# A change to a kernel

A Trainium2 kernel in raw Bass. Each change is traced through the code before it is run; then its result is given, and at the end why.

## The inputs

From the reference program:

~~~python
D_MODEL = 1024
BATCH = 1
SEQ = 1024
DEPTH = 1
N_MIXERS = 2
N_SB_LAYERS = (DEPTH + N_MIXERS - 1) // N_MIXERS
N_NSA_LAYERS = DEPTH // N_MIXERS
N_HEADS = 16
HEAD_DIM = 64
MIX_WIDTH = N_HEADS * HEAD_DIM
N_KV_HEADS = 4
GROUP = N_HEADS // N_KV_HEADS
SB_IN = 3 * MIX_WIDTH
NSA_IN = MIX_WIDTH + 6 * N_KV_HEADS * HEAD_DIM + 3 * N_HEADS
D_FF = ((8 * D_MODEL + 2) // 3 + 255) // 256 * 256
PLE_DIM = 256
Q_BLOCK = 128
REL_BUCKETS = 32
REL_MAX_DIST = 128
CMP_LEN = 32
CMP_STRIDE = 16
CMP_HIDDEN = 256
SEL_LEN = 64
SEL_TOPK = 16
WINDOW = 512
FORCED_SCORE = 100.0
EPS = 1e-6
_first_inputs = first_inputs
_narrow_inputs = first_inputs
EXPAND = 2
D_INNER = EXPAND * D_MODEL
D_CONV = D_INNER // 2
D_RET = D_INNER - D_CONV
RET_HEADS = 4
RET_QK_DIM = 256
RET_V_DIM = D_RET // RET_HEADS
CONV_WIDTH = 31
CHUNK = 128
ROPE_BASE = 10000.0
NORM_EPS = 1e-6
N_IN = 3 * D_CONV + 2 * RET_HEADS * RET_QK_DIM + 2 * D_RET
_first_inputs_2 = second_inputs
CHUNK_3 = 64
def setup_inputs(seed=0):
    out = dict(first_inputs(seed))
    for name, value in second_inputs(seed + 1).items():
        if name != "x":
            out[name + "_2"] = value
    for name, value in third_inputs(seed + 2).items():
        if name != "x":
            out[name + "_3"] = value
    return out
def setup_inputs(seed=0):
    import zlib
    import numpy as np
    out = dict(_drawn_inputs(seed))
    spreads = {}
    factors = {'conv_b_3': 2.71, 'ple_norm_w_3': 4.004}
    for name, (base, spread) in spreads.items():
        noise = np.random.default_rng([zlib.crc32(name.encode()), seed]).standard_normal(out[name].shape)
        drawn = base * np.exp(spread * noise) if base else spread * noise
        out[name] = __import__('jax').numpy.asarray(drawn.astype(out[name].dtype))
    for name, factor in factors.items():
        out[name] = (out[name] * factor).astype(out[name].dtype)
    return out
~~~

## The kernel

This version passes the check below. Parts that the changes do not touch are left out, as marked.

~~~python
from contextlib import ExitStack
import numpy as np
import concourse.bass as bass
from concourse import mybir
P = 128
D = 1024
KT = D // P
T = 1024
HALF = T // 2
F32 = mybir.dt.float32
F32R = mybir.dt.float32r
ACT = mybir.ActivationFunctionType
# ... lines 13 to 19 left out
EXP_AND_LN = 6
CONV_TAPS = 31
RET_HEADS, RET_DIM = 4, 256
CHUNKS = T // P
# ... lines 24 to 28 left out
S5_PAIRS = S5_GROUPS // 2
# ... lines 30 to 32 left out
SSD_HEADS, SSD_P, SSD_GROUPS, SSD_N = 16, 64, 4, 128
SSD_TAPS = 4
XBC_FIRST = 6
PHASES = [
    ("attn", 1, 4 * PAIRS, 128),
# ... lines 38 to 45 stand in the diff
PANEL0, UNIT0 = {}, {}
_p = _u = 0
for _name, _n, _dp, _du in PHASES:
    PANEL0[_name], UNIT0[_name] = _p, _u
# ... lines 50 to 58 left out
ATTN_COST = {"q": 4, "k": 4, "v": 4, "out": 1, "half": 0.5}
PAIR_LAG = 2
FIRST_FREED = [3, 4]
def pair_unit(m, th, paired=True):
# ... lines 63 to 66 left out
def attention_order():
# ... lines 68 to 83 left out
    for j, (within, names) in ATTN_FILL.items():
        keys = [key for name in names for key in project(name)]
        total, done, slot = sum(ATTN_COST[k] for k, _, _ in keys), 0, 0
        for s in range(16):
            fills[8 * j + s // 2, s % 2] = []
        for key in keys:
            slot = min(int(done * 2 * within / total), 2 * within - 1)
# ... lines 91 to 103 left out
TURN_UNIT, TURN_PANEL, TURN_FREED = {}, {}, []
# ... lines 105 to 108 left out
TAPS_STEP = 4
# ... lines 110 to 115 stand in the diff
    "ffn_first": [2, 4, 6, 8],
# ... lines 117 to 119 left out
    "ret": RET_FREED,
# ... lines 121 to 127 stand in the diff
    ("norm_mix", 8), ("norm_ffn", 8), ("norm_ple", 8), ("final_norm", 8),
# ... lines 129 to 139 left out
MATS = ["ones", "ident", "after", "upto", "masked"]
# ... lines 141 to 146 left out
for _i, (_name, _n) in enumerate(NORMS):
# ... lines 148 to 165 left out
def units(name, i=None):
    return Count(i, UNITS[name], UNIT0[name])
def panels(name, i=None):
    return Count(i, PANELS[name], PANEL0[name])
def build(nc, ins, out, last=None):
# ... lines 171 to 174 left out
    ctx = ExitStack()
    with ctx:
        sems = {}
        def S(name):
            if name not in sems:
                sems[name] = ctx.enter_context(nc.semaphore(name))
            return sems[name]
        def sb(name, shape, dt=F32, stack=ctx):
# ... lines 183 to 189 stand in the diff
        raw = sb("raw", [P, 2, KT, P])
        wh = sb("wh", [P, 2, KT, P], F32R)
        wl = sb("wl", [P, 2, KT, P], F32R)
# ... lines 193 to 197 left out
        with ExitStack() as st:
            identr = sb("identr", [P, P], F32R, st)
            maskr = sb("maskr", [P, P], F32R, st)
        dt = sb("dt", [P, CHUNKS, SSD_HEADS])
        da = sb("da", [P, CHUNKS, SSD_HEADS])
# ... lines 203 to 206 left out
        dtmp = sb("dtmp", [P, CHUNKS, SSD_HEADS])
        expA = sb("expA", [P, SSD_HEADS])
# ... lines 209 to 212 left out
        dec = sb("dec", [P, 3, CHUNKS, SSD_HEADS])
        s5c = sb("s5c", [P, 12, S5_PAIRS])
        s5p = sb("s5p", [P, 2, S5_TAU + 1, S5_PAIRS])
        M = {name: mats[:, i, :] for i, name in enumerate(MATS)}
        def col(name, i, n=1):
            return cols[:, COLS[name][0] + i:COLS[name][0] + i + n]
# ... lines 219 to 283 left out
        with ExitStack() as st:
            spill = sb("spill", [P, 2, T], F32, st)
            xc = sb("xc", [P, 2, T + SSD_TAPS - 1], F32, st)
# ... lines 287 to 292 stand in the diff
            b0 = sb("b0", [P, 2, 4, S5_H], F32, st)
# ... lines 294 to 297 left out
        with ExitStack() as st:
# ... lines 299 to 302 left out
            xd = sb("xd", [P, D], F32, st)
# ... lines 304 to 309 stand in the diff
            yd = sb("yd", [P, D], F32, st)
            gz = sb("gz", [P, D], F32, st)
            sq2 = sb("sq2", [P, D], F32, st)
        with ExitStack() as st:
# ... lines 314 to 324 left out
        spills = dram("spills", [3 * KT + 16, P, T])
        y_spill = dram("y_spill", [D, S5_TAU, S5_BLOCKS])
        h_spill = dram("h_spill", [P, KT, T])
# ... lines 328 to 333 left out
        for th, i in ret_steps:
# ... lines 335 to 352 left out
        def width(g):
# ... lines 354 to 360 left out
        def xbc_unit(e):
            return units("xbc_first") + 2 * e if e < XBC_FIRST else units("xbc") + 2 * (e - XBC_FIRST)
        def xbc_panel(e):
            return panels("xbc_first") + e if e < XBC_FIRST else panels("xbc") + (e - XBC_FIRST)
# ... lines 365 to 374 left out
        def evicted(eng, unit):
            eng.wait_ge(S(f"bank_free{unit.b % 2}"), unit.half(1))
        def produced(eng, unit):
            eng.wait_ge(S("unit_done"), unit.value(1))
        def all_evicted(eng, name):
            for b in range(2):
                eng.wait_ge(S(f"bank_free{b}"), (UNIT0[name] + TURNS[name] * UNITS[name]) // 2)
        @block.sync
        def _(sp):
            for s in range(2):
                sp.dma_start(raw[:, s].rearrange("p k n -> p (k n)"), wstream[s]).then_inc(S(f"panel_in{s}"), 16)
            def stream(first, last):
                with sp.Fori(first // 2, last // 2) as i:
                    for s in range(2):
                        sp.wait_ge(S("panel_split"), i * 2 + s - 1)
                        sp.dma_start(raw[:, s].rearrange("p k n -> p (k n)"), wstream[i * 2 + s]).then_inc(
                            S(f"panel_in{s}"), 16)
            def stream_one(q):
                sp.wait_ge(S("panel_split"), q - 1)
                sp.dma_start(raw[:, q % 2].rearrange("p k n -> p (k n)"), wstream[q]).then_inc(
# ... lines 395 to 397 left out
            else:
                q0 = PANEL0["s5_u"] + 4
                stream(2, q0)
                sp.wait_ge(S("norm_low"), SPLIT0["second_final"] + 2 * KT)
# ... lines 402 to 406 left out
                for q in range(q0, q1 + 6):
                    if q == q1:
                        for m in range(2):
                            sp.wait_ge(S(f"spilled{m}"), 4 * 16)
                    for tau in {q1: [0], q1 + 1: [1, 2], q1 + 2: [3, 4], q1 + 3: [5, 6], q1 + 4: [7]}.get(q, []):
# ... lines 412 to 429 stand in the diff
        def _(pool):
            nc.gpsimd.memset(eps[:, :], EPS).then_inc(S("eps"), 1)
            def split(panel, freed):
                slot = panel.b % 2
                pool.wait_ge(S(f"panel_in{slot}"), panel.half(1) * 16)
                if freed is not None:
                    pool.wait_ge(S("unit_done"), freed.value())
                nc.gpsimd.tensor_copy(wh[:, slot], raw[:, slot]).then_inc(S("panel_high"), 1)
                pool.wait_ge(S("panel_high"), panel.value(1))
# ... lines 439 to 475 left out
        def _(pe):
            def mm3(o, lh, ll, rh, rl, start, stop):
                nc.tensor.matmul(o, lh, rh, start=start, stop=False)
                nc.tensor.matmul(o, lh, rl, start=False, stop=False)
                return nc.tensor.matmul(o, ll, rh, start=False, stop=stop)
            def bank_free(unit):
                if unit.i is not None or unit.b >= 2:
                    pe.wait_ge(S(f"bank_free{unit.b % 2}"), unit.half())
            def split_done(panel):
                pe.wait_ge(S("panel_split"), panel.value(1))
            def tile(unit, slot, slabs, rhs, between=None, split=None):
                for th in range(2):
# ... lines 488 to 496 left out
                    mm.then_inc(S("unit_done"), 1)
            def tile_x(unit, panel, high=xh, low=xl, between=None, split=None):
                split_done(panel)
                tile(unit, panel.b % 2, range(KT), [(high[:, k, :], low[:, k, :]) for k in range(KT)], between, split)
            def first_pair(unit, panel, norm):
                split_done(panel + 1)
                slots = [(panel.b + m) % 2 for m in range(2)]
                for th in range(2):
                    t = slice(th * HALF, (th + 1) * HALF)
                    for step in range(KT + PAIR_LAG):
                        if step < KT:
                            pe.wait_ge(S("norm_low"), SPLIT0[norm] + th * KT + step + 1)
                        for m in range(2):
                            k = step - PAIR_LAG * m
                            if not 0 <= k < KT:
                                continue
                            if k == 0:
                                bank_free(unit + pair_unit(m, th))
                            mm = mm3(banks[m][:, :], wh[:, slots[m], k, :], wl[:, slots[m], k, :], xh[:, k, t],
# ... lines 516 to 532 stand in the diff
                    pe.wait_ge(S("w1_ready"), n)
                for c in range(2):
                    for p in range(4):
                        mm = nc.tensor.transpose(banks[2 + c][:, p * P:(p + 1) * P], pb[:, c, p, :, :], M["ident"])
# ... lines 537 to 568 left out
            def s5_outputs(n):
                pe.wait_ge(S("pc_ready"), n + 1)
                if n:
                    pe.wait_ge(S("s5_added"), n)
                else:
                    pe.wait_ge(S("s5_stored"), KT)
                for q in range(8):
                    rows = slice(q % 2 * S5_N, (q % 2 + 1) * S5_N)
                    for c in range(2):
                        mm = nc.tensor.matmul(banks[4 + q % 2][:, q // 2 * P + 1:(q // 2 + 1) * P],
                                              pb[rows, c, q // 2, :, :], s5[rows, c, 4 * n + q // 2, 0:S5_BLOCKS - 1],
                                              start=c == 0, stop=c == 1, skip_group_check=True)
                mm.then_inc(S("s5_carried"), 1)
            def norm_sum(name, k):
# ... lines 583 to 586 left out
                ones = M["ones"][:, 0:1]
# ... lines 588 to 634 left out
            def attn_project(key):
                kind, i, u = key
                unit, panel = a_unit(key), a_panel(key)
# ... lines 638 to 654 left out
                else:
# ... lines 656 to 661 left out
                    for m, s in enumerate(of):
                        slot = (panel.b + n // 4) % 2 if kind == "out" else panel.b % 2
# ... lines 664 to 717 left out
                mm.then_inc(S("value_done"), 1)
# ... lines 719 to 725 stand in the diff
                turn_weights(g, 0)
# ... lines 727 to 738 left out
            if "ffn_first" in run:
# ... lines 740 to 750 left out
                with pe.Fori(0, TURNS["ffn"]) as i:
                    unit, panel = units("ffn", i), panels("ffn", i)
# ... lines 753 to 782 left out
            def gate(name, split, norm):
                for p in range(KT):
                    tile_x(units(name) + 2 * p, panels(name) + p, split=split if p == 0 else None,
                           between=(lambda: norm_sum(norm, p - 2)) if p >= 2 else None)
# ... lines 787 to 800 left out
            def ret_v(hd, half):
                unit, panel = ret_unit("v", hd), ret_panel("v", hd)
# ... lines 803 to 852 left out
                        mm = nc.tensor.matmul(banks[2 + th][:, :], M["ones"], ot[:, m, th * HALF:(th + 1) * HALF],
                                              start=m == 0, stop=m == 1)
# ... lines 855 to 860 left out
                        mm = nc.tensor.matmul(banks[4][:, c:c + 1], qr[:, m, c * P:(c + 1) * P], M["ones"][:, 0:1],
                                              start=m == 0 and c == 0, stop=m == 1, skip_group_check=True)
# ... lines 863 to 878 left out
            def hidden_and_out(name, high, low, sem, norm, in_high=xh, in_low=xl, split=None):
                for kind, i in TURN_ORDER:
                    unit, panel = turn_unit(name, kind, i), panels(name) + TURN_PANEL[kind, i]
# ... lines 882 to 894 left out
                    nc.tensor.matmul(banks[2 + th][:, :], M["ones"], acc[:, th * HALF:(th + 1) * HALF],
                                     start=True, stop=True).then_inc(S("mean_sum"), 1)
# ... lines 897 to 904 left out
            if "s5_u" in run:
                plain("s5_u", "second_final", paired=True)
# ... lines 907 to 931 stand in the diff
                    mm = nc.tensor.transpose(banks[q // 4][:, q % 4 * P:(q % 4 + 1) * P], f[:, c % 2, q, :], M["ident"])
# ... lines 933 to 937 left out
                    mm = nc.tensor.transpose(banks[6][:, q * P:(q + 1) * P], f[:, c % 2, 8 + q, :], M["ident"])
# ... lines 939 to 944 left out
            def ssd_decays(c):
                pe.wait_ge(S("mt_ready"), c + 1)
                for q in range(4):
# ... lines 948 to 951 left out
                    nc.tensor.matmul(banks[seg_banks[q]][:, :], M["after"],
                                     mt[:, 4 * q:4 * q + 4, :].rearrange("p h t -> p (h t)"),
                                     start=True, stop=True).then_inc(S("seg_done"), 1)
# ... lines 955 to 989 left out
            def ssd_spread(c):
                pe.wait_ge(S("rs_inv"), c + 1)
                for g in range(SSD_GROUPS):
                    mm = nc.tensor.matmul(banks[1][:, g * P:(g + 1) * P], rv[:, 1, g:g + 1].broadcast_to([P, P]),
# ... lines 994 to 1000 stand in the diff
                ssd_decays(0)
                ssd_turn_b(0)
                for c in range(CHUNKS):
# ... lines 1004 to 1017 left out
                pe.wait_ge(S("ssd_low"), CHUNKS)
# ... lines 1019 to 1026 left out
        def _(act):
            A = nc.scalar.activation
            def load_functions(table_set):
                act.add_instruction(mybir.InstLoadActFuncSet(
                    name=nc.get_next_instruction_name(), act_func_set_id=table_set, engine=act.engine,
                    ins=[], outs=[]))
# ... lines 1033 to 1072 left out
            def attn_take(key):
# ... lines 1074 to 1076 left out
                if kind == "q":
# ... lines 1078 to 1081 left out
                    A(qT[:, i % 2, u * HALF:(u + 1) * HALF], banks[b][:, :], ACT.Copy, scale=HEAD_DIM ** -0.5
                      ).then_inc(S(f"bank_free{b}"), 1)
                else:
# ... lines 1085 to 1087 left out
                    A(vtok[:, i % 2, 2 * u:2 * u + 2, :], banks[u % 2][:, :].rearrange("p (c n) -> p c n", n=2 * P),
                      ACT.Copy).then_inc(S(f"bank_free{u % 2}"), 1)
# ... lines 1090 to 1095 left out
            for m in range(2):
                A(cf[:, :, m], col("c_2", 0, KT), ACT.Silu).then_inc(S("c_ready"), 1)
# ... lines 1098 to 1104 stand in the diff
                norm_square("mix", k)
            norm_root("mix")
# ... lines 1107 to 1120 left out
            def take_turned(g, c):
# ... lines 1122 to 1126 left out
                for a in range(2):
                    n = parts_before(g, c) + a
                    act.wait_ge(S("at_full"), n + 1)
                    A(at_[:, a, c * HALF:c * HALF + w], banks[6 + n % 2][:, :w], ACT.Copy).then_inc(S("at_ready"), 1)
# ... lines 1131 to 1133 left out
            A(s5c[:, 3, :], s5c[:, 2, :], ACT.Exp).then_inc(S("s5_act"), 1)
# ... lines 1135 to 1358 left out
            def spill_tile(unit, m, th, u, func, permuted):
                produced(act, unit + u)
                bank = (unit + u).b % 2
# ... lines 1362 to 1366 left out
                A(o, b, func).then_inc(S(f"bank_free{bank}"), 1)
            def spill_tiles(name, first, func, permuted=False, paired=False):
                for i in turns(act, 4):
# ... lines 1370 to 1375 left out
                    for m in range(2):
                        before = first // 2 + n if isinstance(n, int) else n + first // 2
                        if not (isinstance(n, int) and before == 0):
                            act.wait_ge(S(f"spilled{m}"), before * 16)
                        if not together:
                            for th in range(2):
                                spill_tile(unit, m, th, 2 * m + th, func, permuted)
# ... lines 1383 to 1394 stand in the diff
                        act.wait_ge(S("w3_in"), n * 128)
# ... lines 1396 to 1402 left out
                    else:
                        act.wait_ge(S("zeroed"), 2)
# ... lines 1405 to 1407 left out
                    for c in range(2):
                        mm = A(w1[:, n % 2, c], banks[2 + c][:, :].rearrange("p (q n) -> p q n", n=P), ACT.Copy)
                    mm.then_inc(S("w1_ready"), 1)
# ... lines 1411 to 1417 stand in the diff
                    mm.then_inc(S("s5_stored"), 1)
# ... lines 1419 to 1424 left out
                def silu(e):
                    act.wait_ge(S("xo_ready"), e + 1)
                    A(spill[:, e % 2, :], spill[:, e % 2, :], ACT.Silu).then_inc(S("xs_ready"), 1)
                    act.wait_ge(S("xs_ready"), e + 1)
# ... lines 1429 to 1434 stand in the diff
                    for th in range(2):
# ... lines 1436 to 1447 stand in the diff
                    for th in range(2):
                        produced(act, unit + th)
                        A(spill[:, m, th * HALF:(th + 1) * HALF], banks[th][:, :], ACT.Silu
                          ).then_inc(S(f"bank_free{th}"), 1)
                        if th == 0 and p < KT:
                            s5_kernel(p)
                    for th in range(2):
                        evicted(act, unit + th)
# ... lines 1456 to 1485 stand in the diff
                    act.wait_ge(S("yd_ready"), c)
                    act.wait_ge(S("xe_ready"), c)
                for q in range(2):
                    mm = A(xt[:, q * 512:(q + 1) * 512], banks[q][:, :], ACT.Copy)
                mm.then_inc(S("xt_ready"), 1)
# ... lines 1491 to 1496 stand in the diff
                    act.wait_ge(S("seg_done"), 4 * c + q + 1)
                    A(lt[:, 4 * q:4 * q + 4, :], banks[seg_banks[q]][:, :].rearrange("p (h t) -> p h t", t=P),
                      ACT.Exp).then_inc(S("lt_ready"), 1)
            def ssd_take_b(c):
# ... lines 1501 to 1503 left out
                A(bt[:, :], banks[6][:, :], ACT.Copy).then_inc(S("bt_ready"), 1)
# ... lines 1505 to 1515 left out
            def ssd_high(c):
                act.wait_ge(S("gn_ready"), c + 1)
# ... lines 1518 to 1526 stand in the diff
                    if c:
                        ssd_high(c - 1)
                    if c + 1 < CHUNKS:
# ... lines 1530 to 1538 left out
            if "glu" in run:
                act.wait_ge(S("ssd_low"), CHUNKS)
# ... lines 1541 to 1545 left out
                for k in range(KT):
# ... lines 1547 to 1555 left out
                    A(y5h[:, k, :], yg[:, k % 2, :], ACT.Copy).then_inc(S("yg_high"), 1)
# ... lines 1557 to 1594 left out
        def _(dve):
            V = nc.vector
            steps_done = 0
            def link(ins):
                nonlocal steps_done
                steps_done += 1
                ins.then_inc(S("vector_step"), 1)
                dve.wait_ge(S("vector_step"), steps_done)
# ... lines 1603 to 1631 left out
            def norm_split(name, gain, mode="split", src=h, taken={}):
                hn, n0 = nb["hn"], SPLIT0[name]
                spread = 2 * INV0[name]
                def scale(i):
# ... lines 1636 to 1972 left out
                        V.tensor_tensor(pt[:, s % 2, c0:c0 + P], banks[4 + s % 2][:, c0:c0 + P], M["upto"], ALU.mult
                                        ).then_inc(S("p_diag"), 1)
# ... lines 1975 to 2055 left out
            if "s5_u" in run:
# ... lines 2057 to 2088 left out
                def s5_product(n):
                    if n:
                        dve.wait_ge(S("s5_carried"), n)
                    complex_product(link, (pb[:, 0], pb[:, 1]), over_tau([bc[:, n, 2], bc[:, n, 3]]), powers(n, 1),
                                    tmp5, conj=True, last=S("pc_ready"))
                def s5_add(n):
                    dve.wait_ge(S("s5_carried"), n + 1)
                    for par in range(2):
                        y = u5[:, 8 * n + par:8 * n + 8:2, 1:]
# ... lines 2098 to 2109 stand in the diff
                    link(TT(new[:, 0], new[:, 0], t2[:, 1], ALU.subtract))
# ... lines 2111 to 2121 stand in the diff
                while m < S5_RUN:
                    last_ = [s5q[:, c, :, m - 1:m].broadcast_to([P, S5_PAIRS, m]) for c in range(2)]
                    tmp = [t[:, 0:S5_PAIRS * m].rearrange("p (q j) -> p q j", j=m) for t in flat5]
                    complex_product(link, [s5q[:, c, :, m:2 * m] for c in range(2)],
                                    [s5q[:, c, :, 0:m] for c in range(2)], last_, tmp)
                    m *= 2
                dve.wait_ge(S("bc_in"), 16)
# ... lines 2129 to 2146 stand in the diff
                for n in range(KT):
                    if n + 1 < KT:
                        s5_kernel(n + 1)
                    if n:
# ... lines 2151 to 2156 stand in the diff
                    next_run(g)
                for e in range(XBC_FIRST, 16):
                    xbc_taps(e)
                    if e < XBC_FIRST + 2:
                        for g in range(2):
                            next_run(4 + 2 * (e - XBC_FIRST) + g)
                    if e in S5_ADD_AFTER:
# ... lines 2164 to 2183 stand in the diff
                return t[:, 8 * q:8 * q + 8].unsqueeze(2).broadcast_to([P, 8, SSD_P])
# ... lines 2185 to 2215 left out
            def ssd_output(c):
# ... lines 2217 to 2229 left out
                V.tensor_tensor(ys[:, :], ys[:, :], yd[:, :], ALU.add).then_inc(S("ys_ready"), 1)
            def ssd_state(c):
# ... lines 2232 to 2235 left out
                for q in range(2):
                    y = state[:, q * 512:(q + 1) * 512]
                    mm = V.tensor_tensor(y, y, banks[6 + q][:, :], ALU.add)
                mm.then_inc(S("state_ready"), 1)
            gz8 = gz[:, :].rearrange("p (k t) -> p k t", t=P)
# ... lines 2241 to 2246 stand in the diff
                    mm = V.tensor_tensor(gz[:, q * 512:(q + 1) * 512], zf[:, c % 2, 4 * q:4 * q + 4, :].rearrange(
# ... lines 2248 to 2263 left out
            def ssd_low(c):
                t = slice(c * P, (c + 1) * P)
                dve.wait_ge(S("ssd_high"), c + 1)
                V.tensor_tensor(xl[:, :, t], gz8, xh[:, :, t].bitcast(F32), ALU.subtract).then_inc(S("ssd_low"), 1)
            if "ssd_out" in run:
# ... lines 2269 to 2276 left out
                for c in range(CHUNKS):
# ... lines 2278 to 2291 left out
                    if c + 1 < CHUNKS:
                        ssd_decay_x(c + 1)
                        ssd_direct(c + 1)
# ... lines 2295 to 2301 stand in the diff
                        produced(dve, units("ssd_out") + (2 * k + th))
                        TT(h[:, k, t], banks[th][:, :], h[:, k, t], ALU.add).then_inc(S(f"bank_free{th}"), 1)
# ... lines 2304 to 2343 left out
def lay_out(a):
    def tiles(w):
        k, n = w.shape
        return w.reshape(k // P, P, n // P, P).transpose(2, 1, 0, 3)
# ... lines 2348 to 2356 left out
    stream = []
# ... lines 2358 to 2380 left out
    for kind, hd in RET_ORDER:
        parts = {"qk": (3, 4), "v": (5,), "out": ()}[kind]
        stream += [w2[part * KT + 2 * hd + m] for part in parts for m in range(2)]
        if kind == "out":
            stream += list(o2[4 + hd])
    pw = tiles(a["conv_pw_2"][0])
    for kind, c in TURN_ORDER:
# ... lines 2388 to 2397 stand in the diff
        stream += [glu[2 * c], glu[2 * c + 1]] if kind == "in" else list(o3[c])
    stream += list(out_pairs(a["w_ple_proj_3"][0])[0])
    stream += list(tiles(a["w_ple_gate_3"][0]))
    stream = np.stack(stream).reshape(len(stream), P, KT * P)
# ... lines 2402 to 2435 left out
    for hd in range(RET_HEADS):
# ... lines 2437 to 2456 left out
~~~

## The check

Each version is built for the chip and then run in the instruction-level simulator with its race detector on. The run must end, and the outputs must be finite and agree with the reference within bounds. A version can fail by a data race, a semaphore race, a deadlock, NaN or inf, wrong values, a read of memory that it has not written, or a refusal by the build. The simulator fills memory that was never written with NaN and refuses most reads of bytes that still belong to an earlier tile.

## Change 1, to the kernel above

~~~diff
--- before.py
+++ after.py
@@ -38,8 +38,8 @@
     ("ffn_first", 1, 4, 8), ("ffn", (FF_CHUNKS - 1) // 2, 12, 48), ("ffn_last", 1, 2, 16),
     ("side1", 1, 2, 16), ("gate1", 4, 2, 4),
     ("conv", KT, 4, 8), ("ret", 1, 8 * RET_HEADS, 28 * RET_HEADS), ("pw", 1, 16, 80),
-    ("s5_u", 4, 2, 4), ("xbc_first", XBC_FIRST // 2, 2, 4), ("s5_z", 4, 2, 4), ("ssd_z", 4, 2, 4),
-    ("xbc", 8 - XBC_FIRST // 2, 2, 4), ("dt", 1, 2, 2),
+    ("s5_u", 4, 2, 4), ("xbc_first", XBC_FIRST // 2, 2, 4), ("s5_z", 4, 2, 4), ("ssd_z", 3, 2, 4),
+    ("dt", 1, 2, 2), ("xbc", 8 - XBC_FIRST // 2, 2, 4), ("z_last", 1, 2, 4),
     ("ssd_out", 4, 2, 4), ("glu", 1, 16, 80),
     ("side3", 1, 2, 16), ("gate3", 4, 2, 4),
 ]
@@ -110,6 +110,7 @@
 CONV_LOADS = [2, 4, 0, 6]
 CONV_DONE = [2 * (n + 1) for n in range(KT)]
 S5_OUT_AFTER = {n + 7: n for n in range(8)}
+DT_TURN, DT_SOFT, DT_DECAY, DEC_SUM = 10, 12, 13, 14
 S5_ADD_AFTER = {e + 1: n for e, n in S5_OUT_AFTER.items()}
 PANEL_UNITS = {
     "attn": ATTN_FREED,
@@ -121,7 +122,7 @@
     "pw": TURN_FREED, "glu": TURN_FREED,
     "dt": [2, 2],
 }
-for _name in ("gate1", "s5_u", "xbc_first", "s5_z", "ssd_z", "xbc", "ssd_out", "gate3"):
+for _name in ("gate1", "s5_u", "xbc_first", "s5_z", "ssd_z", "xbc", "z_last", "ssd_out", "gate3"):
     PANEL_UNITS[_name] = [2, 4]
 COLS, _c = {}, 0
 for _name, _n in [
@@ -183,7 +184,10 @@
             return stack.enter_context(nc.sbuf_tensor(name, shape, dt))
         def dram(name, shape):
             return nc.dram_tensor(name, shape, F32, kind="Internal").ap()
-        banks = [ctx.enter_context(nc.psum_tensor(f"bank{b}", [P, 512], F32)) for b in range(8)]
+        banks = [ctx.enter_context(nc.psum_tensor(f"bank{b}", [P, 512], F32)) for b in range(2)]
+        with ExitStack() as st:
+            scan_a, scan_t1, scan_t2 = [st.enter_context(nc.psum_tensor(f"scan{n}", [P, 2 * 512], F32)) for n in range(3)]
+        banks += [ctx.enter_context(nc.psum_tensor(f"bank{b}", [P, 512], F32)) for b in range(2, 8)]
         h = sb("h", [P, KT, T])
         xh = sb("xh", [P, KT, T], F32R)
         xl = sb("xl", [P, KT, T], F32R)
@@ -287,6 +291,7 @@
             s5t = sb("s5t", [P, 2, 4, S5_TAU, S5_H], F32, st)
             pb = sb("pb", [P, 2, 4, S5_TAU, S5_H], F32, st)
             w1 = sb("w1", [P, 2, 2, 4, P], F32, st)
+            dt_rows = w1[0:SSD_HEADS, 0, :, :, :].rearrange("p c q n -> p (c q n)")
             w3 = sb("w3", [P, 2, 8, S5_TAU, S5_H], F32, st)
             s5q = sb("s5q", [P, 2, S5_PAIRS, S5_RUN], F32, st)
             gm = sb("gm", [P, 8, S5_H], F32, st)
@@ -304,6 +309,7 @@
             xe = sb("xe", [P, D], F32, st)
             mt = sb("mt", [P, SSD_HEADS, P], F32, st)
             lt = sb("lt", [P, SSD_HEADS, P], F32, st)
+            z_tiles = lt[:, :, :].rearrange("p (m h) t -> p m (h t)", m=2)
             sm = sb("sm", [P, SSD_GROUPS, P], F32, st)
             state = sb("state", [P, D], F32, st)
             ys = sb("ys", [P, D], F32, st)
@@ -412,18 +418,20 @@
                         sp.dma_start(u5[tau * S5_H:(tau + 1) * S5_H, :, :], u_channels[:, :, tau, :]
                                      ).then_inc(S("u5_in"), 16)
                     stream_one(q)
-                q2 = PANEL0["ssd_out"] + 4
+                q2 = PANEL0["ssd_out"] + 2
                 stream(q1 + 6, q2)
-                for m in range(2):
-                    sp.wait_ge(S(f"spilled{m}"), 16 * (12 + KT))
                 for c in range(CHUNKS):
+                    for m in range(2 if c == 0 else 0):
+                        sp.wait_ge(S(f"spilled{m}"), 16 * 19)
                     if c >= 2:
                         sp.wait_ge(S("gz_ready"), c - 1)
                     t = slice(c * P, (c + 1) * P)
                     sp.dma_start(f[:, c % 2], spills[3 * KT:3 * KT + 16, :, t].rearrange("k p t -> p k t")
                                  ).then_inc(S(f"f_in{c % 2}"), 16)
+                    for m in range(2 if c == 0 else 0):
+                        sp.wait_ge(S(f"spilled{m}"), 16 * 20)
                     sp.dma_start(zf[:, c % 2], spills[2 * KT:3 * KT, :, t].rearrange("k p t -> p k t")
-                                 ).then_inc(S(f"f_in{c % 2}"), 16)
+                                 ).then_inc(S(f"z_in{c % 2}"), 16)
                 stream(q2, n_panels)
             sp.wait_ge(S("stored"), 128)
         @block.gpsimd
@@ -516,17 +524,6 @@
                                      xl[:, k, t], k == 0, k == KT - 1)
                             if k == KT - 1:
                                 mm.then_inc(S("unit_done"), 1)
-            def tile_tokens(unit, panel, width=P, per_bank=4):
-                split_done(panel)
-                slot = panel.b % 2
-                for th in range(2):
-                    bank_free(unit + th)
-                    for q in range(4):
-                        t = slice((4 * th + q) * P, (4 * th + q + 1) * P)
-                        for k in range(KT):
-                            mm = mm3(banks[th][:, q * width:(q + 1) * width], xh[:, k, t], xl[:, k, t],
-                                     wh[:, slot, k, :width], wl[:, slot, k, :width], k == 0, k == KT - 1)
-                    mm.then_inc(S("unit_done"), 1)
             def s5_kernel(n):
                 pe.wait_ge(S("pb_ready"), n + 1)
                 if n:
@@ -719,7 +716,7 @@
             first_pair(units("attn"), panels("attn"), "mix")
             for key in ATTN_START[4:]:
                 attn_project(key)
-            pe.wait_ge(S("maskr_ready"), 1)
+            pe.wait_ge(S("c_ready"), 4)
             for g in range(2):
                 scores(g, 0)
             for g in range(STEPS):
@@ -907,25 +904,49 @@
                 for e in range(XBC_FIRST):
                     tile_x(xbc_unit(e), xbc_panel(e))
                 pe.wait_ge(S("h_kept"), 4 * KT)
-                for p in range(16):
+                for p in range(14):
                     name, m = ("s5_z", p) if p < 8 else ("ssd_z", p - 8)
                     tile_x(units(name) + 2 * m, panels(name) + m,
                            between=(lambda: s5_kernel(p)) if p < KT else None)
                     if 0 <= p - 1 < KT:
                         s5_inputs(p - 1)
+                split_done(panels("dt"))
+                for th in range(2):
+                    bank_free(units("dt") + th)
+                    t = slice(th * HALF, (th + 1) * HALF)
+                    for k in range(KT):
+                        slot = PANEL0["dt"] % 2
+                        mm = mm3(banks[th][0:SSD_HEADS, :], wh[:, slot, k, 0:SSD_HEADS], wl[:, slot, k, 0:SSD_HEADS],
+                                 xh[:, k, t], xl[:, k, t], k == 0, k == KT - 1)
+                    mm.then_inc(S("unit_done"), 1)
+                def dt_turn():
+                    for th in range(2):
+                        evicted(pe, units("dt") + th)
+                    for c in range(CHUNKS):
+                        mm = nc.tensor.transpose(banks[2][:, c * SSD_HEADS:(c + 1) * SSD_HEADS],
+                                                 dt_rows[:, c * P:(c + 1) * P], M["ident"][0:SSD_HEADS, 0:SSD_HEADS])
+                    mm.then_inc(S("dt_step"), 1)
+                def dec_sum():
+                    pe.wait_ge(S("da_ready"), 1)
+                    for r, name in enumerate(("upto", "after", "ones")):
+                        mm = nc.tensor.matmul(banks[3][:, r * P:(r + 1) * P], M[name],
+                                              da[:, :, :].rearrange("p c h -> p (c h)"), start=True, stop=True)
+                    mm.then_inc(S("dec_sum"), 1)
+                def within_xbc(e):
+                    n = S5_OUT_AFTER.get(e - 2)
+                    if n is not None:
+                        s5_outputs(n)
+                    if e == DT_TURN:
+                        dt_turn()
+                    if e == DEC_SUM:
+                        dec_sum()
                 for e in range(XBC_FIRST, 16):
-                    n = S5_OUT_AFTER.get(e - 2)
-                    tile_x(xbc_unit(e), xbc_panel(e),
-                           between=(lambda: s5_outputs(n)) if n is not None else None)
+                    tile_x(xbc_unit(e), xbc_panel(e), between=lambda: within_xbc(e))
                 s5_outputs(S5_OUT_AFTER[14])
-                tile_tokens(units("dt"), panels("dt"), SSD_HEADS)
-                pe.wait_ge(S("da_ready"), 1)
-                for r, name in enumerate(("upto", "after", "ones")):
-                    mm = nc.tensor.matmul(banks[2][:, r * P:(r + 1) * P], M[name],
-                                          da[:, :, :].rearrange("p c h -> p (c h)"), start=True, stop=True)
-                mm.then_inc(S("dec_sum"), 1)
+                for m in range(2):
+                    tile_x(units("z_last") + 2 * m, panels("z_last") + m)
             def ssd_turn_x(c):
-                pe.wait_ge(S(f"f_in{c % 2}"), (c // 2 + 1) * 32)
+                pe.wait_ge(S(f"f_in{c % 2}"), (c // 2 + 1) * 16)
                 if c:
                     pe.wait_ge(S("gn_ready"), c - 1)
                 for q in range(8):
@@ -994,7 +1015,7 @@
                                           M["ident"], start=True, stop=True)
                 mm.then_inc(S("rs_spread"), 1)
             if "ssd_out" in run:
-                all_evicted(pe, "dt")
+                all_evicted(pe, "z_last")
                 pe.wait_ge(S("dec_ready"), 1)
                 ssd_turn_x(0)
                 ssd_scores(0)
@@ -1098,7 +1119,7 @@
             act.wait_ge(S("c_ready"), 2)
             A(ch[:, :, :], cf[:, :, :], ACT.Copy).then_inc(S("c_ready"), 1)
             A(identr[:, :], M["ident"], ACT.Copy)
-            A(maskr[:, :], M["masked"], ACT.Copy).then_inc(S("maskr_ready"), 1)
+            A(maskr[:, :], M["masked"], ACT.Copy).then_inc(S("c_ready"), 1)
             act.wait_ge(S("eps"), 1)
             for k in range(KT):
                 act.wait_ge(S(f"pair_in{k // 2}"), 16)
@@ -1383,12 +1404,19 @@
                         for th in range(2):
                             evicted(act, unit + pair_unit(m, th, together))
                         act.dma_start(spills[n * 2 + (first + m)], spill[:, m, :]).then_inc(S(f"spilled{m}"), 16)
+            def ssd_steps(c):
+                act.wait_ge(S("da_ready"), 1)
+                if c:
+                    act.wait_ge(S("seg_done"), 4 * c)
+                for hd in range(SSD_HEADS):
+                    mm = A(mt[:, hd, :], M["upto"], ACT.Copy, scale=da[:, c, hd:hd + 1])
+                mm.then_inc(S("mt_ready"), 1)
             if "s5_u" in run:
                 norm_highs("second_final", taken={
                     PAIR_TAKEN[m]: lambda m=m: spill_tile(units("s5_u"), m, 0, m, ACT.Copy, True) for m in range(2)})
                 spill_tiles("s5_u", 0, ACT.Copy, True, True)
                 act.wait_ge(S("h_kept"), 4 * KT)
-                act.dma_start(h_spill[:, :, :], h[:, :, :]).then_inc(S("h_saved"), 16)
+                act.dma_start(h_spill[:, :, :], h[:, :, :]).then_inc(S("h_moved"), 16)
                 def s5_kernel(n):
                     act.wait_ge(S("gm_done"), n + 1)
                     if n:
@@ -1411,7 +1439,7 @@
                 def s5_inputs(n):
                     act.wait_ge(S("s5_in"), n + 1)
                     if n == 0:
-                        act.wait_ge(S("h_saved"), 16)
+                        act.wait_ge(S("h_moved"), 16)
                     for c in range(2):
                         mm = A(s5[:, c, 4 * n:4 * n + 4, :], banks[4 + c][:, :].rearrange("p (q b) -> p q b", b=P),
                                ACT.Copy)
@@ -1429,6 +1457,14 @@
                     act.dma_start(spills[3 * KT + e], spill[:, e % 2, :]).then_inc(S(f"spilled{e % 2}"), 16)
                     if e in S5_ADD_AFTER:
                         y_store(S5_ADD_AFTER[e])
+                def first_tap(e):
+                    if e == 0:
+                        act.wait_ge(S("zeroed"), 3)
+                    for th in range(2):
+                        evicted(act, xbc_unit(e) + th)
+                    act.wait_ge(S(f"spilled{e % 2}"), ((4 if e < XBC_FIRST else 11) + e // 2) * 16)
+                    A(spill[:, e % 2, :], xc[:, e % 2, 0:T], ACT.Identity, bias=col("conv_b_3", e),
+                      scale=col("conv_w_3", e * SSD_TAPS)).then_inc(S("x_first"), 1)
                 def take_xbc(e):
                     if e >= 2:
                         act.wait_ge(S("xo_ready"), e - 1)
@@ -1436,12 +1472,13 @@
                         produced(act, xbc_unit(e) + th)
                         A(xc[:, e % 2, SSD_TAPS - 1 + th * HALF:SSD_TAPS - 1 + (th + 1) * HALF], banks[th][:, :],
                           ACT.Copy).then_inc(S(f"bank_free{th}"), 1)
+                    first_tap(e)
                     if e != 0 and e != XBC_FIRST:
                         silu(e - 1)
                 for e in range(XBC_FIRST):
                     take_xbc(e)
                 silu(XBC_FIRST - 1)
-                for p in range(16):
+                for p in range(14):
                     unit = units("s5_z") + 2 * p
                     m = p % 2
                     act.wait_ge(S(f"spilled{m}"), (4 + XBC_FIRST // 2 + p // 2) * 16)
@@ -1456,30 +1493,40 @@
                     act.dma_start(spills[KT + p], spill[:, m, :]).then_inc(S(f"spilled{m}"), 16)
                     if 0 <= p - 1 < KT:
                         s5_inputs(p - 1)
+                for th in range(2):
+                    produced(act, units("dt") + th)
+                    A(dt_rows[:, th * HALF:(th + 1) * HALF], banks[th][0:SSD_HEADS, :], ACT.Copy
+                      ).then_inc(S(f"bank_free{th}"), 1)
+                def softplus():
+                    act.wait_ge(S("dt_step"), 2)
+                    A(dtmp[:, :, :], dt[:, :, :], ACT.Abs).then_inc(S("dt_step"), 1)
+                    load_functions(EXP_AND_LN)
+                    act.wait_ge(S("dt_step"), 3)
+                    A(dtmp[:, :, :], dtmp[:, :, :], ACT.Exp, scale=-1.0).then_inc(S("dt_step"), 1)
+                    act.wait_ge(S("dt_step"), 4)
+                    A(dtmp[:, :, :], dtmp[:, :, :], ACT.Ln, bias=1.0).then_inc(S("dt_step"), 1)
+                    A(expA[:, :], col("A_log_3", 0, 16), ACT.Exp).then_inc(S("dt_step"), 1)
                 for e in range(XBC_FIRST, 16):
                     take_xbc(e)
+                    if e == DT_SOFT:
+                        softplus()
                 silu(15)
-                act.wait_ge(S("s5_carried"), KT)
-                act.dma_start(h[:, :, :], h_spill[:, :, :]).then_inc(S("h_back"), 16)
-                for b in range(2):
-                    evicted(act, units("dt") + b)
-                A(dtmp[:, :, :], dt[:, :, :], ACT.Abs).then_inc(S("dt_act"), 1)
+                act.wait_ge(S("pc_ready"), KT)
+                for m in range(2):
+                    unit = units("z_last") + 2 * m
+                    for th in range(2):
+                        produced(act, unit + th)
+                        A(z_tiles[:, m, th * HALF:(th + 1) * HALF], banks[th][:, :], ACT.Silu
+                          ).then_inc(S(f"bank_free{th}"), 1)
+                    for th in range(2):
+                        evicted(act, unit + th)
+                    act.dma_start(spills[KT + 14 + m], z_tiles[:, m, :]).then_inc(S(f"spilled{m}"), 16)
+                    if m == 0:
+                        ssd_steps(0)
                 load_functions(EXP_AND_LN)
-                act.wait_ge(S("dt_act"), 1)
-                A(dtmp[:, :, :], dtmp[:, :, :], ACT.Exp, scale=-1.0).then_inc(S("dt_act"), 1)
-                act.wait_ge(S("dt_act"), 2)
-                A(dtmp[:, :, :], dtmp[:, :, :], ACT.Ln, bias=1.0).then_inc(S("dt_act"), 1)
-                A(expA[:, :], col("A_log_3", 0, 16), ACT.Exp).then_inc(S("dt_act"), 1)
                 act.wait_ge(S("dec_sum"), 1)
-                A(dec[:, :, :, :].rearrange("p r c h -> p (r c h)"), banks[2][:, 0:3 * P], ACT.Exp
+                A(dec[:, :, :, :].rearrange("p r c h -> p (r c h)"), banks[3][:, 0:3 * P], ACT.Exp
                   ).then_inc(S("dec_ready"), 1)
-            def ssd_steps(c):
-                act.wait_ge(S("da_ready"), 1)
-                if c:
-                    act.wait_ge(S("seg_done"), 4 * c)
-                for hd in range(SSD_HEADS):
-                    mm = A(mt[:, hd, :], M["upto"], ACT.Copy, scale=da[:, c, hd:hd + 1])
-                mm.then_inc(S("mt_ready"), 1)
             def ssd_take_x(c):
                 act.wait_ge(S("x_turned"), c + 1)
                 if c:
@@ -1491,6 +1538,8 @@
             def ssd_exp(c):
                 if c == 0:
                     act.wait_ge(S("y_stored"), KT * S5_TAU * 16)
+                    for m in range(2):
+                        act.wait_ge(S(f"spilled{m}"), 16 * 20)
                 else:
                     act.wait_ge(S("intra_done"), c)
                 for q in range(4):
@@ -1518,9 +1567,10 @@
                 A(xh[:, :, c * P:(c + 1) * P], gz[:, :].rearrange("p (k t) -> p k t", t=P), ACT.Copy
                   ).then_inc(S("ssd_high"), 1)
             if "ssd_out" in run:
-                ssd_steps(0)
                 ssd_take_x(0)
                 ssd_exp(0)
+                act.wait_ge(S("s5_carried"), KT)
+                act.dma_start(h[:, :, :], h_spill[:, :, :]).then_inc(S("h_moved"), 16)
                 ssd_take_b(0)
                 ssd_steps(1)
                 for c in range(CHUNKS):
@@ -2098,12 +2148,11 @@
                         mm = TT(y, y, banks[4 + par][:, :].rearrange("p (g b) -> p g b", b=P)[:, :, 1:], ALU.add)
                     mm.then_inc(S("s5_added"), 1)
                 runs = s5.rearrange("p c q (g j) -> p c q g j", j=S5_RUN)
-                pb_flat = pb[:, :, :, :, :].rearrange("p c q a h -> p (c q a h)")
-                s5t_flat = s5t[:, :, :, :, :].rearrange("p c q a h -> p (c q a h)")
+                powers_a = scan_a[:, :].rearrange("p (c q j) -> p c q j", c=2, q=S5_PAIRS)
                 def advance(new, old, a, shape):
                     size = 2 * S5_PAIRS * shape[-1]
                     t1, t2 = [t[:, 0:size].rearrange("p (c q n) -> p c q n", c=2, q=S5_PAIRS)
-                              for t in (pb_flat, s5t_flat)]
+                              for t in (scan_t1, scan_t2)]
                     link(TT(t1, a[0], old, ALU.mult))
                     link(TT(t2, a[1], old, ALU.mult))
                     link(TT(new, new, t1, ALU.add))
@@ -2111,11 +2160,11 @@
                     link(TT(new[:, 1], new[:, 1], t2[:, 0], ALU.add))
                 def within_run(j):
                     shape = [P, 2, S5_PAIRS, S5_RUNS]
-                    a = [s5q[:, c, :, 0:1].unsqueeze(1).broadcast_to(shape) for c in range(2)]
+                    a = [powers_a[:, c, :, 0:1].unsqueeze(1).broadcast_to(shape) for c in range(2)]
                     advance(runs[:, :, :, :, j], runs[:, :, :, :, j - 1], a, shape)
                 def next_run(g):
                     shape = [P, 2, S5_PAIRS, S5_RUN]
-                    a = [s5q[:, c].unsqueeze(1).broadcast_to(shape) for c in range(2)]
+                    a = [powers_a[:, c].unsqueeze(1).broadcast_to(shape) for c in range(2)]
                     advance(runs[:, :, :, g, :], runs[:, :, :, g - 1, S5_RUN - 1:S5_RUN].broadcast_to(shape), a, shape)
                 link(V.tensor_copy(s5q[:, :, :, 0], s5p[:, :, S5_TAU, :]))
                 m = 1
@@ -2129,18 +2178,22 @@
                 s5_kernel(0)
                 def xbc_taps(e):
                     m = e % 2
-                    for th in range(2):
-                        evicted(dve, xbc_unit(e) + th)
-                    dve.wait_ge(S(f"spilled{m}"), ((4 if e < XBC_FIRST else 12) + e // 2) * 16)
-                    for k in range(SSD_TAPS):
+                    dve.wait_ge(S("x_first"), e + 1)
+                    for k in range(1, SSD_TAPS):
                         w = col("conv_w_3", e * SSD_TAPS + k)
                         o, a_in = spill[:, m, :], xc[:, m, k:k + T]
-                        if k == 0:
-                            V.tensor_scalar(o, a_in, w, col("conv_b_3", e), ALU.mult, ALU.add).then_inc(S("x_step"), 1)
-                            continue
-                        dve.wait_ge(S("x_step"), 3 * e + k)
+                        if k > 1:
+                            dve.wait_ge(S("x_step"), 2 * e + k - 1)
                         V.scalar_tensor_tensor(o, a_in, w, o, ALU.mult, ALU.add).then_inc(
                             S("x_step" if k < SSD_TAPS - 1 else "xo_ready"), 1)
+                def step_widths():
+                    dve.wait_ge(S("dt_step"), 6)
+                    V.scalar_tensor_tensor(dt[:, :, :], dt[:, :, :], 0.0, dtmp[:, :, :], ALU.max, ALU.add
+                                           ).then_inc(S("dt_step"), 1)
+                    dve.wait_ge(S("dt_step"), 7)
+                    V.scalar_tensor_tensor(da[:, :, :], dt[:, :, :], -1.0,
+                                           expA[:, :].unsqueeze(1).broadcast_to([P, CHUNKS, SSD_HEADS]), ALU.mult,
+                                           ALU.mult).then_inc(S("da_ready"), 1)
                 dve.wait_ge(S("zeroed"), 3)
                 for e in range(XBC_FIRST):
                     xbc_taps(e)
@@ -2151,6 +2204,7 @@
                         s5_local(n - 1)
                 s5_local(KT - 1)
                 dve.wait_ge(S("s5_stored"), KT)
+                link(V.tensor_copy(powers_a, s5q[:, :, :, :]))
                 for j in range(1, S5_RUN):
                     within_run(j)
                 for g in range(1, 4):
@@ -2164,20 +2218,13 @@
                         s5_add(S5_ADD_AFTER[e])
                     if e in S5_OUT_AFTER:
                         s5_product(S5_OUT_AFTER[e])
-                for b in range(2):
-                    produced(dve, units("dt") + b)
-                    V.tensor_tensor(dt[:, 4 * b:4 * b + 4, :],
-                                    banks[b][:, 0:64].rearrange("p (c h) -> p c h", h=SSD_HEADS),
-                                    col("dt_bias_3", 0, 16).unsqueeze(1).broadcast_to([P, 4, SSD_HEADS]), ALU.add
-                                    ).then_inc(S(f"bank_free{b}"), 1)
-                dve.wait_ge(S("dt_act"), 4)
-                V.scalar_tensor_tensor(dt[:, :, :], dt[:, :, :], 0.0, dtmp[:, :, :], ALU.max, ALU.add
-                                       ).then_inc(S("dt_ready"), 1)
-                dve.wait_ge(S("dt_ready"), 1)
-                V.scalar_tensor_tensor(da[:, :, :], dt[:, :, :], -1.0,
-                                       expA[:, :].unsqueeze(1).broadcast_to([P, CHUNKS, SSD_HEADS]), ALU.mult,
-                                       ALU.mult).then_inc(S("da_ready"), 1)
-                dve.wait_ge(S("da_ready"), 1)
+                    if e == DT_TURN:
+                        dve.wait_ge(S("dt_step"), 1)
+                        V.tensor_tensor(dt[:, :, :], banks[2][:, 0:P].rearrange("p (c h) -> p c h", h=SSD_HEADS),
+                                        col("dt_bias_3", 0, 16).unsqueeze(1).broadcast_to([P, CHUNKS, SSD_HEADS]), ALU.add
+                                        ).then_inc(S("dt_step"), 1)
+                    if e == DT_DECAY:
+                        step_widths()
             def heads(t, q):
                 return t[:, q * 512:(q + 1) * 512].rearrange("p (h d) -> p h d", d=SSD_P)
             def per_head(t, q):
@@ -2241,6 +2288,7 @@
             gz4 = gz[:, :].rearrange("p (g m t) -> p g m t", g=SSD_GROUPS, t=P)
             def ssd_gate(c):
                 dve.wait_ge(S("y_turned"), c + 1)
+                dve.wait_ge(S(f"z_in{c % 2}"), (c // 2 + 1) * 16)
                 if c:
                     dve.wait_ge(S("ssd_low"), c)
                 for q in range(2):
@@ -2295,7 +2343,7 @@
                 ssd_scale(CHUNKS - 1)
                 ssd_low(CHUNKS - 1)
             if "glu" in run:
-                dve.wait_ge(S("h_back"), 16)
+                dve.wait_ge(S("h_moved"), 32)
                 for k in range(KT):
                     for th in range(2):
                         t = slice(th * HALF, (th + 1) * HALF)
@@ -2388,10 +2436,10 @@
         stream += [pw[2 * c], pw[2 * c + 1]] if kind == "in" else list(o2[c])
     w3 = a["w_in_3"][0]
     wide = list(tiles(w3[:, :5 * D]))
-    stream += wide[:KT] + wide[3 * KT:3 * KT + XBC_FIRST] + wide[KT:3 * KT] + wide[3 * KT + XBC_FIRST:]
     wdt = np.zeros((D, 2 * P), np.float32)
     wdt[:, :SSD_HEADS] = w3[:, 5 * D:]
-    stream += list(tiles(wdt))
+    stream += wide[:KT] + wide[3 * KT:3 * KT + XBC_FIRST] + wide[KT:3 * KT - 2] + list(tiles(wdt))
+    stream += wide[3 * KT + XBC_FIRST:] + wide[3 * KT - 2:3 * KT]
     stream += list(tiles(a["w_out_3"][0][D:]))
     glu, o3 = tiles(a["s5_w_glu_3"]  [0]), out_pairs(a["w_out_3"][0][:D])
     for kind, c in TURN_ORDER:
~~~

### Trace

1. The diff, hunk by hunk.
 - PHASES: ssd_z drops to 3 turns; dt moves before xbc; z_last (2 panels, 4 units) is added.
 - DT_TURN, DT_SOFT, DT_DECAY and DEC_SUM are 10, 12, 13, 14. PANEL_UNITS gains z_last.
 - PSUM: scan_a, scan_t1 and scan_t2, two banks each, alias banks 2-3, 4-5 and 6-7.
 - dt_rows is a view of w1; z_tiles is a view of lt.
 - SP: f waits for spilled at 16*19, zf for 16*20; new semaphores z_in0 and z_in1.
 - PE: 14 z tiles, dt with its columns as output rows, dt_turn (bank 2), dec_sum (bank 3), two z_last tiles; maskr_ready folds into c_ready.
 - ACT: first_tap, softplus, dt_rows, z_last into z_tiles; ssd_steps(0) earlier; h_moved replaces h_saved and h_back.
 - DVE: the scan through PSUM, taps 1 to 3, step_widths, a z_in wait, h_moved 32.
 - lay_out: new stream order.

2. Stream order. wide has 40 tiles: 0-7 u, 8-23 z, 24-39 xbc. The new stream is 0-7, 24-29, 8-21, two dt tiles, 30-39, 22-23. PHASES gives 8, 6, 8+6, 2, 10, 2 panels. The two agree, and `xbc_unit` goes by name.

3. PSUM operands on VectorE. In `advance`, `TT(t1, a[0], old, ALU.mult)` has a[0] in PSUM and old in SBUF; `TT(new, new, t1, ALU.add)` has only t1 in PSUM. The Trainium skill's PSUM page says a second PSUM input reads as zeros; each operation here has exactly one. Sizes: s5q is viewed as (2, 32, 16) = 1024 floats, two banks, and the run-to-run temporaries are also 1024. They fit.

4. Can the scan collide with other users of banks 2-7? It starts after `dve.wait_ge(S("s5_stored"), KT)`. ACT increments that after its bank 4-5 reads, and PE's s5_inputs follows w1_ready, so bank 2-3 reads are over. It ends with next_run(7) at e=7, ahead of s5_product(0) in the same iteration. PE first writes banks 4-5 in s5_outputs(0) at e=9 behind `pe.wait_ge(S("pc_ready"), n + 1)`; dt_turn writes bank 2 at e=10 and dec_sum bank 3 at e=14. The pc_ready wait orders all of them.

5. dt_rows. It covers w1[0:16, 0], 1024 floats per row. The last reader of slot 0 is s5_inputs(6); ACT passed `act.wait_ge(S("s5_in"), n + 1)` for n=6 before the copy. PE's `evicted(pe, units("dt") + th)` precedes the [16,128] transposes against a 16x16 identity. The operands are legal.

6. dt_step. PE makes 1; DVE waits 1 and makes 2; ACT waits 2, 3 and 4 and makes 3, 4, 5, then 6 for expA; DVE waits 6 and makes 7. Each wait needs every earlier increment. For a cycle: DVE at e=10 waits for PE's dt_turn, inside tile 10, and x_first 11 already implies tile 10 finished. DVE at e=13 waits for softplus, which follows take_xbc(12). dec_sum at e=14 follows s5_outputs(5), which is what DVE's s5_add(5) at e=13 needs. No cycle appears.

7. Taps. first_tap(e) increments x_first to e+1, which DVE awaits. The two x_step increments per e match `2 * e + k - 1`: for e=0, waits 1 and 2; for e=15, 31 and 32. xc slot reuse waits for xo_ready at e-1, after both readers of e-2. Spill slot reuse waits `(4 if e < XBC_FIRST else 11) + e // 2`: e=6 gives 14 = 4+3+7, e=15 gives 18. Those counts are exact.

8. z_tiles and memory. Lines 294-297 and 299-302 are left out, so the bytes under lt cannot be placed. The first write follows pc_ready at KT and, through `produced`, PE's s5_outputs(7). The move ahead of the y_stored wait stays an open risk. ssd_exp(0) later waits for spilled at 320 before rewriting lt, so the outgoing DMA's source is safe.

9. h_moved: the second DMA is issued long after ACT waited 16, and DVE waits 32. c_ready: four increments all from ACT, and PE waits all four. f_in and z_in: c=2 loads wait `gz_ready` at 1, which follows the c=0 waits for 16. These are ordered.

10. spilled{m}. The totals per slot are u 4, xbc_first 3 (7), z 7 (14), xbc 5 (19), z_last 1 (20). SP now waits `S(f"spilled{m}"), 16 * 19` before loading f. May DMA number 20 be in flight while number 19 is unfinished? Number 19 for m=0 is issued by silu(14), inside take_xbc(15); for m=1 by silu(15). Number 20 is `act.dma_start(spills[KT + 14 + m], z_tiles[:, m, :]).then_inc(S(f"spilled{m}"), 16)`. Between the two for m=0 ACT waits on xo_ready, xs_ready, pc_ready, unit_done and bank_free, among others. The last printed spilled wait is in first_tap, 18*16 for e=14 and 15.

11. Does another path supply the order? Earlier spills were safe because each reused spill[:, m], so a count wait stood before the write. z_tiles is a different buffer, and that wait vanished with it. SP's own wait stands only before the f and zf loads and the panels from `q2` on, which are all used after z_last, so it holds back no z_last DMA.

12. Can completion order rescue it? The Trainium skill's DMA page states that completion is not FIFO per issuing engine, and that two DMAs in flight on one semaphore can jointly fill a count before the first has landed. Numerically, 288 plus 8 increments from number 19 and 8 from number 20 is 304 = 16*19, so SP proceeds while part of `spills[3 * KT + 14]` is unwritten. The wait can be met by different increments. The old wait, 16*20, was the full total and had no such ambiguity. The new zf wait at 320 is again a full total.

13. The data consequence is that `f` could read spills rows, and overwrite SBUF that aliases spill, before the store ends. In actual timing number 19 probably lands first, since z_last needs whole matmul tiles, so values would likely come out right. The fault is in the semaphore ordering.

14. Weighing. PSUM aliasing, the dt chain, the taps and the stream order close. The lt alias cannot be settled. The wait at 16*19 on a semaphore that the unordered z_last DMA also increments is visible on printed lines, so the forecast is a semaphore race on spilled0 or spilled1. The main doubt is whether the detector treats DMAs issued from one queue as ordered.

Verdict before the run: it fails with a semaphore race (chance of passing: 33 in 100).

### Result

The version failed with a semaphore race.

~~~text
SemaphoreRace: Activation (I-20287) increments semaphore 105:spilled0 from 304 to 320 and is not ordered after SP (I-141)'s wait for it >= 304, which can be met by Activation (I-20257) (incremented it to 304) and also by this update: on hardware the wait may pass after either.
~~~

## Trying a fix

Step 10, with steps 11 and 12, found this: SP (I-141) waits for spilled0 at 304, and Activation (I-20287) moves it to 320 without order after I-20257 or that wait. Activation must await 16 * 19 before each z_tiles store; this mends spilled1 too and keeps the split loads.

~~~diff
--- before.py
+++ after.py
@@ -1521,4 +1521,5 @@
                     for th in range(2):
                         evicted(act, unit + th)
+                    act.wait_ge(S(f"spilled{m}"), 16 * 19)
                     act.dma_start(spills[KT + 14 + m], z_tiles[:, m, :]).then_inc(S(f"spilled{m}"), 16)
                     if m == 0:
~~~

The new wait orders the twentieth store on each semaphore after all nineteen increments that SP's wait counts, so nothing else can meet 304. Both nineteenth stores are issued earlier by silu(14) and silu(15), so no cycle arises, and no count changes. The remaining risk is a second fault: the bytes under lt are not printed, and z_tiles is written before the wait on y_stored. Chance of passing: 82 in 100.

The patched version passed the check.

The run confirms that the race is gone and that no fault hidden behind it shows; the patched version was not run on a chip. The patch cures the fault and keeps the split loads. It gives up the freedom to issue each z_last store before the nineteenth on its semaphore has landed, and ACT's later instructions stand behind that wait. The wait for `spilled1` lies in the same loop and was not tested alone. A full-total wait by SP, 320 before `f`, would also do, but would undo the split.

## Why change 1 failed

An increment that a wait for at least a count did not count is safe when it is ordered after that wait, or after the increments that the wait counted. The Trainium skill's DMA page supplies the reason: completion is not FIFO per issuing engine. On a chip `f` could by that page take stale rows of `spills` (not run). Before the change SP waited `16 * (12 + KT)`, the full total, so no later store could meet it.

The trace in hindsight. The cause was reached: steps 10 to 12 decided it and hold. The result settles step 14's doubt: the check does not take these two stores' increments of `spilled0` as ordered, though both are issued from one queue. Step 8 rested on left-out lines about the memory under `lt`; the patched version keeps that early write and passes, which clears it for the simulator alone. Step 13's timing, "probably lands first", was a guess, and its overwritten alias of `spill` rests on unprinted allocations.

To carry over. When a wait moves from a semaphore's final total to an earlier count, check that each later increment of that semaphore is ordered after the wait itself, or after the increments that the wait counts, above all where a new source buffer drops the reuse wait.
